# A change to a kernel

A Trainium2 kernel in Tile. Each change is traced through the code before it is run; then its result is given, and at the end why.

## The reference

~~~python
import math
import jax, jax.numpy as jnp
from jax import lax
import numpy as np
D_MODEL = 1024
BATCH = 1
SEQ = 1024
DEPTH = 2
CHUNK = 64
N_A_LAYERS = DEPTH // 2
N_B_LAYERS = DEPTH - N_A_LAYERS
RET_HEADS = 8
RET_QK_DIM = D_MODEL // RET_HEADS
RET_V_DIM = 2 * RET_QK_DIM
RET_QK_WIDTH = RET_HEADS * RET_QK_DIM
RET_WIDTH = RET_HEADS * RET_V_DIM
RET_IN_WIDTH = 2 * RET_QK_WIDTH + 2 * RET_WIDTH
DIFF_HEADS = 8
DIFF_HEAD_DIM = D_MODEL // (2 * DIFF_HEADS)
DIFF_V_DIM = 2 * DIFF_HEAD_DIM
DIFF_QK_WIDTH = DIFF_HEADS * 2 * DIFF_HEAD_DIM
DIFF_WIDTH = DIFF_HEADS * DIFF_V_DIM
DIFF_IN_WIDTH = DIFF_QK_WIDTH + DIFF_WIDTH
KV_WIDTH = DIFF_QK_WIDTH + DIFF_WIDTH
ROPE_THETA = 10000.0
Q_BLOCK = 128
EPS = 1e-6
kernel_name = "yoco_retention_diffattn_sandwich"
def rmsnorm(x, g):
    xf = x.astype(jnp.float32)
    y = xf * lax.rsqrt(jnp.mean(xf * xf, axis=-1, keepdims=True) + EPS)
    return (y * g.astype(jnp.float32)).astype(x.dtype)
def rope(x):
    s, dim = x.shape[1], x.shape[-1]
    half = dim // 2
    inv = ROPE_THETA ** (-jnp.arange(half, dtype=jnp.float32) / half)
    ang = jnp.arange(s, dtype=jnp.float32)[:, None] * inv[None, :]
    shape = (1, s) + (1,) * (x.ndim - 3) + (half,)
    cos = jnp.cos(ang).reshape(shape)
    sin = jnp.sin(ang).reshape(shape)
    xf = x.astype(jnp.float32)
    x1, x2 = xf[..., :half], xf[..., half:]
    return jnp.concatenate([x1 * cos - x2 * sin, x1 * sin + x2 * cos], axis=-1).astype(x.dtype)
def retention(q, k, v):
    b, s, h, dk = q.shape
    dv = v.shape[-1]
    n = s // CHUNK
    log_gamma = jnp.log1p(-jnp.exp2(-5.0 - jnp.arange(h, dtype=jnp.float32)))
    pos = jnp.arange(CHUNK, dtype=jnp.float32)
    diff = pos[:, None] - pos[None, :]
    decay_mask = jnp.where(diff[None] >= 0,
                           jnp.exp(jnp.maximum(diff, 0.0)[None] * log_gamma[:, None, None]),
                           0.0)
    q_decay = jnp.exp((pos[None, :] + 1.0) * log_gamma[:, None])[:, :, None]
    k_decay = jnp.exp((CHUNK - 1.0 - pos[None, :]) * log_gamma[:, None])[:, :, None]
    chunk_decay = jnp.exp(CHUNK * log_gamma)[None, :, None, None]
    def to_chunks(t):
        return t.astype(jnp.float32).reshape(b, n, CHUNK, h, t.shape[-1]).transpose(1, 0, 3, 2, 4)
    qc = to_chunks(q)
    kc = to_chunks(k) * (dk ** -0.5)
    vc = to_chunks(v)
    scores = jnp.einsum('nbhid,nbhjd->nbhij', qc, kc) * decay_mask[None, None]
    intra = jnp.einsum('nbhij,nbhje->nbhie', scores, vc)
    def step(state, inp):
        q_i, k_i, v_i = inp
        inter = jnp.einsum('bhcd,bhde->bhce', q_i * q_decay, state)
        state = state * chunk_decay + jnp.einsum('bhcd,bhce->bhde', k_i * k_decay, v_i)
        return state, inter
    state0 = jnp.zeros((b, h, dk, dv), jnp.float32)
    _, inter = lax.scan(step, state0, (qc, kc, vc))
    o = (intra + inter).transpose(1, 0, 3, 2, 4).reshape(b, s, h, dv)
    mu = jnp.mean(o, axis=-1, keepdims=True)
    var = jnp.mean(jnp.square(o - mu), axis=-1, keepdims=True)
    return (o - mu) * lax.rsqrt(var + EPS)
def diff_attention(q, k, v, lam):
    b, s, h, _, dh = q.shape
    dv = v.shape[-1]
    nblk = s // Q_BLOCK
    scale = dh ** -0.5
    qb = q.reshape(b, nblk, Q_BLOCK, h, 2, dh).transpose(1, 0, 2, 3, 4, 5)
    kf = k.astype(jnp.float32)
    vf = v.astype(jnp.float32)
    key_chunk = jnp.arange(s) // CHUNK
    neg = jnp.finfo(jnp.float32).min
    def block(args):
        q_i, i = args
        q_chunk = (i * Q_BLOCK + jnp.arange(Q_BLOCK)) // CHUNK
        mask = key_chunk[None, :] <= q_chunk[:, None]
        sc = jnp.einsum('bqhtd,bkhtd->bhtqk', q_i.astype(jnp.float32), kf) * scale
        p = jax.nn.softmax(jnp.where(mask, sc, neg), axis=-1)
        w = p[:, :, 0] - lam * p[:, :, 1]
        return jnp.einsum('bhqk,bkhe->bqhe', w, vf)
    out = lax.map(block, (qb, jnp.arange(nblk)))
    return out.transpose(1, 0, 2, 3, 4).reshape(b, s, h, dv)
def setup_inputs(seed: int = 0) -> dict:
    key = jax.random.key(seed)
    ks = jax.random.split(key, 16)
    f32 = jnp.float32
    def nrm(k, shape, scale):
        return jax.random.normal(k, shape, f32) * scale
    return {
        "x": nrm(ks[0], (BATCH, SEQ, D_MODEL), 1.0),
        "pre_norm": 1.0 + nrm(ks[1], (DEPTH, D_MODEL), 0.02),
        "post_norm": 1.0 + nrm(ks[2], (DEPTH, D_MODEL), 0.02),
        "w_in_a": nrm(ks[3], (N_A_LAYERS, D_MODEL, RET_IN_WIDTH), D_MODEL ** -0.5),
        "w_out_a": nrm(ks[4], (N_A_LAYERS, RET_WIDTH, D_MODEL), RET_WIDTH ** -0.5),
        "kv_norm": 1.0 + nrm(ks[5], (D_MODEL,), 0.02),
        "w_kv": nrm(ks[6], (D_MODEL, KV_WIDTH), D_MODEL ** -0.5),
        "w_in_b": nrm(ks[7], (N_B_LAYERS, D_MODEL, DIFF_IN_WIDTH), D_MODEL ** -0.5),
        "lam_q1": nrm(ks[8], (N_B_LAYERS, DIFF_HEAD_DIM), 0.1),
        "lam_k1": nrm(ks[9], (N_B_LAYERS, DIFF_HEAD_DIM), 0.1),
        "lam_q2": nrm(ks[10], (N_B_LAYERS, DIFF_HEAD_DIM), 0.1),
        "lam_k2": nrm(ks[11], (N_B_LAYERS, DIFF_HEAD_DIM), 0.1),
        "sub_norm_b": 1.0 + nrm(ks[12], (N_B_LAYERS, DIFF_V_DIM), 0.02),
        "w_out_b": nrm(ks[13], (N_B_LAYERS, DIFF_WIDTH, D_MODEL), DIFF_WIDTH ** -0.5),
    }
def reference(x, pre_norm, post_norm, w_in_a, w_out_a, kv_norm, w_kv, w_in_b,
              lam_q1, lam_k1, lam_q2, lam_k2, sub_norm_b, w_out_b):
    b, s, _ = x.shape
    k_shared = None
    v_shared = None
    for layer in range(DEPTH):
        h = rmsnorm(x, pre_norm[layer])
        if layer < N_A_LAYERS:
            proj = h @ w_in_a[layer]
            q = proj[..., :RET_QK_WIDTH].reshape(b, s, RET_HEADS, RET_QK_DIM)
            k = proj[..., RET_QK_WIDTH:2 * RET_QK_WIDTH].reshape(b, s, RET_HEADS, RET_QK_DIM)
            v = proj[..., 2 * RET_QK_WIDTH:2 * RET_QK_WIDTH + RET_WIDTH].reshape(b, s, RET_HEADS, RET_V_DIM)
            gate = proj[..., 2 * RET_QK_WIDTH + RET_WIDTH:]
            o = retention(rope(q), rope(k), v).reshape(b, s, RET_WIDTH)
            y = (o.astype(x.dtype) * jax.nn.silu(gate)) @ w_out_a[layer]
        else:
            j = layer - N_A_LAYERS
            if k_shared is None:
                kv = rmsnorm(x, kv_norm) @ w_kv
                k_shared = rope(kv[..., :DIFF_QK_WIDTH].reshape(b, s, DIFF_HEADS, 2, DIFF_HEAD_DIM))
                v_shared = kv[..., DIFF_QK_WIDTH:].reshape(b, s, DIFF_HEADS, DIFF_V_DIM)
            lambda_init = 0.8 - 0.6 * math.exp(-0.3 * layer)
            lam = (jnp.exp(jnp.sum(lam_q1[j].astype(jnp.float32) * lam_k1[j].astype(jnp.float32)))
                   - jnp.exp(jnp.sum(lam_q2[j].astype(jnp.float32) * lam_k2[j].astype(jnp.float32)))
                   + lambda_init)
            proj = h @ w_in_b[layer - N_A_LAYERS]
            q = rope(proj[..., :DIFF_QK_WIDTH].reshape(b, s, DIFF_HEADS, 2, DIFF_HEAD_DIM))
            gate = proj[..., DIFF_QK_WIDTH:]
            o = diff_attention(q, k_shared, v_shared, lam)
            o = rmsnorm(o, sub_norm_b[j]) * (1.0 - lambda_init)
            o = o.reshape(b, s, DIFF_WIDTH).astype(x.dtype)
            y = (o * jax.nn.silu(gate)) @ w_out_b[j]
        x = x + rmsnorm(y, post_norm[layer])
    return x
_drawn_inputs = setup_inputs
def setup_inputs(seed=0):
    import zlib
    import numpy as np
    out = dict(_drawn_inputs(seed))
    spreads = {}
    factors = {'kv_norm': 3.019, 'lam_k1': 8.0, 'lam_q2': 8.0, 'sub_norm_b': 5.363}
    for name, (base, spread) in spreads.items():
        noise = np.random.default_rng([zlib.crc32(name.encode()), seed]).standard_normal(out[name].shape)
        drawn = base * np.exp(spread * noise) if base else spread * noise
        out[name] = __import__('jax').numpy.asarray(drawn.astype(out[name].dtype))
    for name, factor in factors.items():
        out[name] = (out[name] * factor).astype(out[name].dtype)
    return out
~~~

## The kernel

This version passes the check below.

~~~python
import math
from contextlib import ExitStack
import numpy as np
import concourse.bass as bass
import concourse.tile as tile
from concourse import mybir
from concourse._compat import with_exitstack
from concourse.masks import make_identity
F32 = mybir.dt.float32
F32R = mybir.dt.float32r
AF = mybir.ActivationFunctionType
ALU = mybir.AluOpType
AX = mybir.AxisListType
P = 128
D = 1024
S = 1024
NC = S // P
NS = D // P
H = 8
DV = 256
EPS = 1e-6
LAM_INIT = 0.8 - 0.6 * math.exp(-0.3 * 1)
NEG = -3.0e38
def f32(ap):
    return ap.bitcast(F32)
@with_exitstack
def yoco_kernel(ctx: ExitStack, tc: tile.TileContext, a: dict):
    nc = tc.nc
    const = ctx.enter_context(tc.tile_pool(name="const", bufs=1))
    sb = ctx.enter_context(tc.tile_pool(name="sb", bufs=1))
    dram = ctx.enter_context(tc.tile_pool(name="dram", bufs=1, space=bass.MemoryType.DRAM))
    psum = ctx.enter_context(tc.tile_pool(name="psum", bufs=1, space=bass.MemoryType.PSUM))
    ogd = dram.tile([S, 2 * D], F32, name="ogd")
    y0d = dram.tile([S, D], F32, name="y0d")
    x2d = dram.tile([S, D], F32, name="x2d")
    og2d = dram.tile([S, D], F32, name="og2d")
    qd = dram.tile([H, 4, 64, S], F32, name="qd")
    kd = dram.tile([H, 2, 2, 64, S], F32, name="kd")
    vd = dram.tile([S, D], F32, name="vd")
    gd = dram.tile([S, D], F32, name="gd")
    uid = iter(range(1 << 30))
    BUFS = {"x": 4, "w": 12, "wa": 8, "st": 5, "k": 6, "m": 48, "u": 2}
    def sbuf(tag, shape, dt, nm):
        return sb.tile(shape, dt, name=f"{nm}_{next(uid)}", tag=tag, bufs=BUFS[tag])
    def xt(shape, nm, dt=F32R):
        return sbuf("x", shape, dt, nm)
    def wt(shape, nm, dt=F32R):
        return sbuf("w", shape, dt, nm)
    def wta(shape, nm, dt=F32R):
        return sbuf("wa", shape, dt, nm)
    def st_(shape, nm):
        return sbuf("st", shape, F32, nm)
    def kt(shape, nm, dt=F32):
        return sbuf("k", shape, dt, nm)
    def sm(n):
        return sbuf("m", [P, n], F32, "m")
    PB = {"g": 2, "s2": 2, "s": 1, "po": 1}
    def ps(tag, n=512):
        return psum.tile([P, n], F32, name=f"p{tag}_{next(uid)}", tag=tag, bufs=PB[tag])
    gains = const.tile([P, 25], F32, name="gains")
    g_pre0, g_pre1, g_kv, g_sub = gains[:, 0:8], gains[:, 8:16], gains[:, 16:24], gains[:, 24:25]
    ident = const.tile([P, P], F32, name="ident")
    mhalf = const.tile([P, 4], F32, name="mhalf")
    rstd = const.tile([P, NC], F32, name="rstd")
    avec = const.tile([P, NC, H], F32, name="avec")
    svec = const.tile([P, NC, H], F32, name="svec")
    s2vec = const.tile([P, NC, H], F32, name="s2vec")
    dvs = const.tile([P, 2, H], F32, name="dvs")
    mask = const.tile([P, P], F32, name="mask")
    def split(hi, lo, src, scale=None):
        if scale is None:
            nc.scalar.activation(hi, src, AF.Copy)
            nc.vector.tensor_tensor(out=lo, in0=src, in1=f32(hi), op=ALU.subtract)
        else:
            nc.scalar.activation(hi, src, AF.Copy, scale=scale)
            nc.vector.scalar_tensor_tensor(
                out=lo, in0=src, scalar=scale, in1=f32(hi), op0=ALU.mult, op1=ALU.subtract
            )
    def mm3(out, ops, first=True, last=True):
        n = 3 * len(ops)
        i = 0
        for lh, ll, rh, rl in ops:
            for l, r in ((lh, rh), (lh, rl), (ll, rh)):
                nc.tensor.matmul(out, l, r, start=(first and i == 0), stop=(last and i == n - 1))
                i += 1
    def rsqrt(out, in_, mul, add, n=1):
        t = sm(n)
        nc.vector.tensor_scalar(out=t, in0=in_, scalar1=mul, scalar2=add, op0=ALU.mult, op1=ALU.add)
        nc.gpsimd.tensor_tensor(out=out, in0=t, in1=mhalf[:, 0:n], op=ALU.pow)
    tabA = const.tile([P, 2 * S], F32, name="tabA", tag="tab")
    cosA = tabA[:, 0 : NC * 64].rearrange("p (c d) -> p c d", c=NC)
    ssinA = tabA[:, NC * 64 : NC * 192].rearrange("p (c e d) -> p c e d", c=NC, e=2)
    xT = [[xt([P, NS, 512], f"xT{th}{hl}") for hl in range(2)] for th in range(2)]
    def load_x(c, parts=1):
        th, o = c // 4, (c % 4) * P
        n = NS // parts
        st = st_([P, NS, P], "stx")
        for i in range(parts):
            sl = slice(i * n, (i + 1) * n)
            nc.sync.dma_start(st[:, sl], a["xT"][c, :, sl])
            split(xT[th][0][:, sl, o : o + P], xT[th][1][:, sl, o : o + P], st[:, sl])
    def stats_x(c):
        xr = st_([P, D], "xr")
        nc.sync.dma_start(xr, a["x"][c * P : (c + 1) * P, :])
        junk = kt([P, D], "junk")
        ssq = sm(1)
        nc.scalar.activation(junk, xr, AF.Square, accum_out=ssq)
        r = rstd[:, c : c + 1]
        rsqrt(r, ssq, 1.0 / D, EPS)
        nc.vector.tensor_scalar(out=avec[:, c, :], in0=dvs[:, 0, :], scalar1=r, scalar2=r, op0=ALU.mult, op1=ALU.mult)
        nc.vector.tensor_scalar(out=svec[:, c, :], in0=dvs[:, 1, :], scalar1=r, scalar2=None, op0=ALU.mult)
        nc.vector.tensor_tensor(out=s2vec[:, c, :], in0=svec[:, c, :], in1=svec[:, c, :], op=ALU.mult)
    def load_qkv(h, s, tiles):
        w = wt([P, 2, 512], f"wq{h}{s}")
        tiles.append(w)
        st = st_([P, 512], "stw")
        nc.sync.dma_start(st, a["wa"][h, s, :, 0:512])
        split(w[:, 0, :], w[:, 1, :], st, g_pre0[:, s : s + 1])
    def load_gate(h, s, tiles):
        w = wta([P, 2, 2, 256], f"wg{h}{s}")
        st = st_([P, 2, 256], "stg")
        nc.sync.dma_start(st, a["wa"][h, s : s + 2, :, 512:768].rearrange("s p c -> p s c"))
        for i in range(2):
            split(w[:, i, 0], w[:, i, 1], st[:, i], g_pre0[:, s + i : s + i + 1])
            tiles.append(w[:, i])
    def load_wa(h):
        wq, wg = [], []
        for s in range(NS):
            load_qkv(h, s, wq)
            if s % 2 == 1:
                load_gate(h, s - 1, wg)
        return wq, wg
    nc.sync.dma_start(gains, a["gains"])
    load_x(0, parts=2)
    wq, wg = [], []
    load_qkv(0, 0, wq)
    load_qkv(0, 1, wq)
    load_x(1)
    for s in range(2, NS):
        load_qkv(0, s, wq)
    make_identity(nc, ident)
    nc.vector.memset(mhalf, -0.5)
    nc.sync.dma_start(dvs, a["dvs"])
    nc.sync.dma_start(cosA, a["cosA"])
    nc.sync.dma_start(ssinA, a["ssinA"])
    stats_x(0)
    for s in range(0, NS, 2):
        load_gate(0, s, wg)
    nc.sync.dma_start(mask, a["mask"])
    load_x(2)
    stats_x(1)
    w_next = (wq, wg)
    def xs(c, s):
        th, o = c // 4, (c % 4) * P
        return xT[th][0][:, s, o : o + P], xT[th][1][:, s, o : o + P]
    def gemm_qkv(pqs, wq, slabs):
        for s in slabs:
            for c, pq in pqs:
                mm3(pq, [(*xs(c, s), wq[s][:, 0, :], wq[s][:, 1, :])], s == 0, s == NS - 1)
    def rotate(u):
        c = u["c"]
        pq, pp, wg = u["pq"], u["pp"], u["wg"]
        a1 = kt([P, 1024], "a1")
        r1, r2 = kt([P, 1024], "r1", F32R), kt([P, 768], "r2", F32R)
        t1, t2, qk, og = (a1[:, i * 256 : i * 256 + 256] for i in range(4))
        u.update(qk=qk, qkT=t1, sc=t2[:, 0:P], og=og)
        u["v"] = r1[:, 0:512].rearrange("p (a d) -> p a d", a=2)
        u["us"] = r1[:, 512:1024].rearrange("p (a d) -> p a d", a=2)
        u["kk"], u["qq"], u["ss"] = (r2[:, i * 256 : i * 256 + 256].rearrange("p (a d) -> p a d", a=2) for i in range(3))
        q4 = pq[:, 0:256].rearrange("p (f e d) -> p f e d", f=2, e=2)
        o4 = lambda t: t.rearrange("p (e f d) -> p f e d", e=2, f=2)
        cb = cosA[:, c, :].unsqueeze(1).unsqueeze(1).to_broadcast([P, 2, 2, 64])
        snb = ssinA[:, c].unsqueeze(2).to_broadcast([P, 2, 2, 64])
        nc.vector.tensor_tensor(out=o4(t1), in0=q4, in1=cb, op=ALU.mult)
        nc.vector.tensor_tensor(out=o4(t2), in0=q4[:, ::-1], in1=snb, op=ALU.mult)
        nc.gpsimd.tensor_tensor(out=qk, in0=t1, in1=t2, op=ALU.add)
        split(u["v"][:, 0, :], u["v"][:, 1, :], pq[:, 256:512], avec[:, c, u["h"] : u["h"] + 1])
    def gate_and_transpose(u):
        c, qk, qkT = u["c"], u["qk"], u["qkT"]
        pgt = u["pp"][:, 0:256]
        mm3(pgt, [(*xs(c, s), u["wg"][s][:, 0, :], u["wg"][s][:, 1, :]) for s in range(NS)])
        pt = ps("s", 256)
        nc.tensor.transpose(pt[:, 0:P], qk[:, 0:P], ident)
        nc.tensor.transpose(pt[:, P:256], qk[:, P:256], ident)
        nc.scalar.activation(qkT, pt, AF.Copy)
        nc.scalar.activation(u["og"], pgt, AF.Silu, scale=rstd[:, c : c + 1])
        if c < NC - 1:
            kk = u["kk"]
            nc.scalar.activation(kk[:, 0, :], qk[:, P:256], AF.Copy)
            nc.gpsimd.tensor_tensor(out=kk[:, 1, :], in0=qk[:, P:256], in1=f32(kk[:, 0, :]), op=ALU.subtract)
        if c > 0:
            qq = u["qq"]
            nc.scalar.activation(qq[:, 0, :], qkT[:, 0:P], AF.Copy)
            nc.gpsimd.tensor_tensor(out=qq[:, 1, :], in0=qkT[:, 0:P], in1=f32(qq[:, 0, :]), op=ALU.subtract)
    def score(u):
        qkT, sc, ss = u["qkT"], u["sc"], u["ss"]
        pS = ps("po", P)
        nc.tensor.matmul(pS, qkT[:, P:256], qkT[:, 0:P], start=True, stop=True)
        nc.vector.tensor_tensor(out=sc, in0=pS, in1=mask, op=ALU.mult)
        nc.scalar.activation(ss[:, 0, :], sc, AF.Copy)
        nc.vector.tensor_tensor(out=ss[:, 1, :], in0=sc, in1=f32(ss[:, 0, :]), op=ALU.subtract)
    state = {}
    def combine(u):
        h, c = u["h"], u["c"]
        v, us, kk, qq, ss, og = (u[x] for x in ("v", "us", "kk", "qq", "ss", "og"))
        g128 = (1.0 - 2.0 ** (-5.0 - h)) ** P
        pU, pk = u["pp"][:, 512:768], u["pp"][:, 768:1024]
        U = state.get("U")
        ops = [(ss[:, 0, :], ss[:, 1, :], v[:, 0, :], v[:, 1, :])]
        if c > 0:
            nc.scalar.activation(us[:, 0, :], U, AF.Copy, scale=g128)
            nc.vector.scalar_tensor_tensor(
                out=us[:, 1, :], in0=U, scalar=g128, in1=f32(us[:, 0, :]), op0=ALU.mult, op1=ALU.subtract
            )
            ops.append((qq[:, 0, :], qq[:, 1, :], us[:, 0, :], us[:, 1, :]))
        mm3(pU, ops)
        if c < NC - 1:
            mm3(pk, [(kk[:, 0, :], kk[:, 1, :], v[:, 0, :], v[:, 1, :])])
            Un = sbuf("u", [P, 256], F32, "U")
            if c == 0:
                nc.vector.tensor_copy(Un, pk)
            else:
                nc.vector.scalar_tensor_tensor(out=Un, in0=U, scalar=g128, in1=pk, op0=ALU.mult, op1=ALU.add)
            state["U"] = Un
        st6, mv, r = sm(6), sm(2), sm(1)
        nc.vector.bn_stats(st6, pU)
        nc.vector.bn_aggr(mv, st6)
        rsqrt(r, mv[:, 1:2], s2vec[:, c, h : h + 1], EPS)
        nc.vector.scalar_tensor_tensor(out=og, in0=pU, scalar=mv[:, 0:1], in1=og, op0=ALU.subtract, op1=ALU.mult)
        nc.vector.tensor_scalar(
            out=og, in0=og, scalar1=r, scalar2=svec[:, c, h : h + 1], op0=ALU.mult, op1=ALU.mult
        )
        nc.sync.dma_start(ogd[c * P : (c + 1) * P, h * DV : (h + 1) * DV], og)
    prev = None
    early = [ps("g"), ps("g")]
    gemm_qkv(list(enumerate(early)), w_next[0], range(NS))
    for i in range(H * NC):
        h, c = divmod(i, NC)
        if c == 0:
            wq, wg = w_next
        u = {"h": h, "c": c, "wg": wg, "pp": ps("s2", 1024)}
        u["pq"] = early[i] if i < 2 else ps("g")
        if i >= 2:
            gemm_qkv([(c, u["pq"])], wq, range(0, NS // 2))
        if prev:
            score(prev)
        if i >= 2:
            gemm_qkv([(c, u["pq"])], wq, range(NS // 2, NS))
        rotate(u)
        if prev:
            combine(prev)
        gate_and_transpose(u)
        prev = u
        if h == 0 and c + 2 < NC:
            if c + 3 < NC:
                load_x(c + 3)
            stats_x(c + 2)
        if c == (1 if h else 5) and h + 1 < H:
            w_next = load_wa(h + 1)
    score(prev)
    combine(prev)
    def load_wo(src, f, gain, hi, lo):
        st = st_([P, D], "sto")
        nc.sync.dma_start(st, src[f * P : (f + 1) * P, :])
        split(hi, lo, st, gain)
        return hi, lo
    def transposed(dst_h, dst_l, src):
        for q in range(2):
            pt = ps("s2", 512)
            for j in range(4):
                f = q * 4 + j
                nc.tensor.transpose(pt[:, j * P : (j + 1) * P], src[:, f * P : (f + 1) * P], ident)
            pv = pt.rearrange("p (j q) -> p j q", j=4)
            split(dst_h[:, q * 4 : q * 4 + 4, :], dst_l[:, q * 4 : q * 4 + 4, :], pv)
    def run(steps, lags):
        for i in range(NC + max(lags)):
            for f, lag in zip(steps, lags):
                if 0 <= i - lag < NC:
                    f(i - lag)
    gp0 = const.tile([P, D], F32, name="gp0", tag="gp")
    nc.sync.dma_start(gp0, a["post"][0:1, :].to_broadcast([P, D]))
    xw = [xt([P, 4, D], f"xw{hl}") for hl in range(2)]
    wo0 = [load_wo(a["woa"], f, None, xw[0][:, f, :], xw[1][:, f, :]) for f in range(4)]
    wo0 += [load_wo(a["woa"], f, None, wta([P, D], "woh"), wta([P, D], "wol")) for f in range(4, 8)]
    wo1 = []
    x2T = []
    T = {}
    def prep(grp, t):
        og = st_([P, D], "og")
        nc.sync.dma_start(og, ogd[t * P : (t + 1) * P, grp * D : (grp + 1) * D])
        oh, ol = kt([P, NS, P], "oh", F32R), kt([P, NS, P], "ol", F32R)
        transposed(oh, ol, og)
        T[t] = [og, oh, ol]
    def gemm0(t):
        og, oh, ol = T.pop(t)
        y = kt([P, D], "y")
        for hf in range(2):
            py = ps("g")
            cs = slice(hf * 512, hf * 512 + 512)
            mm3(py, [(oh[:, f, :], ol[:, f, :], wo0[f][0][:, cs], wo0[f][1][:, cs]) for f in range(8)])
            nc.scalar.activation(y[:, cs], py, AF.Copy)
        nc.sync.dma_start(y0d[t * P : (t + 1) * P, :], y)
        f = 8 + t
        wtag = wt if t < 6 else wta
        wo1.append(load_wo(a["woa"], f, None, wtag([P, D], "woh"), wtag([P, D], "wol")))
    def gemm1(t):
        ts_ = slice(t * P, (t + 1) * P)
        og, oh, ol = T[t]
        y = kt([P, D], "y")
        nc.sync.dma_start(y, y0d[ts_, :])
        xr = st_([P, D], "xr")
        nc.sync.dma_start(xr, a["x"][ts_, :])
        for hf in range(2):
            py = ps("g")
            cs = slice(hf * 512, hf * 512 + 512)
            mm3(py, [(oh[:, f, :], ol[:, f, :], wo1[f][0][:, cs], wo1[f][1][:, cs]) for f in range(8)])
            nc.vector.tensor_tensor(out=y[:, cs], in0=py, in1=y[:, cs], op=ALU.add)
        ssq, r = sm(1), sm(1)
        nc.scalar.activation(og, y, AF.Square, accum_out=ssq)
        rsqrt(r, ssq, 1.0 / D, EPS)
        nc.vector.scalar_tensor_tensor(out=y, in0=y, scalar=r, in1=gp0, op0=ALU.mult, op1=ALU.mult)
        nc.vector.tensor_tensor(out=xr, in0=y, in1=xr, op=ALU.add)
        nc.sync.dma_start(x2d[ts_, :], xr)
        ssq2, r2 = sm(1), sm(1)
        nc.scalar.activation(og, xr, AF.Square, accum_out=ssq2)
        rsqrt(r2, ssq2, 1.0 / D, EPS)
        nc.scalar.activation(y, xr, AF.Copy, scale=r2)
        T[t] = y
    def fin1(t):
        th, o = t // 4, (t % 4) * P
        if t % 4 == 0:
            x2T.append([xt([P, NS, 512], f"x2T{th}{hl}") for hl in range(2)])
        transposed(x2T[th][0][:, :, o : o + P], x2T[th][1][:, :, o : o + P], T.pop(t))
    run([lambda t: prep(0, t), gemm0], [0, 1])
    run([lambda t: prep(1, t), gemm1, fin1], [0, 1, 2])
    tabB = const.tile([P, 2 * S], F32, name="tabB", tag="tab")
    cosB, sinB = tabB[:, 0:S], tabB[:, S:]
    nc.sync.dma_start(cosB, a["cosB"])
    nc.sync.dma_start(sinB, a["sinB"])
    gp = const.tile([P, D], F32, name="gp1", tag="gp")
    def project(th):
        tk = slice(th * 512, th * 512 + 512)
        xh, xl = x2T[th]
        for p in range(4):
            for X in range(2):
                gain = g_pre1 if X == 0 else g_kv
                wb = []
                for s in range(NS):
                    st = st_([P, 512], "stb")
                    nc.sync.dma_start(st, a["wb"][X, p, s])
                    w = wt([P, 2, 512], f"wb{X}{p}{s}")
                    split(w[:, 0, :], w[:, 1, :], st, gain[:, s : s + 1])
                    wb.append(w)
                pab = []
                for half in range(2):
                    cs = slice(half * P, half * P + P)
                    pp = ps("g")
                    mm3(pp, [(wb[s][:, 0, cs], wb[s][:, 1, cs], xh[:, s, :], xl[:, s, :]) for s in range(NS)])
                    pab.append(pp)
                    yield 5.2
                pA, pB = pab
                scale = 0.125 if X == 0 else 1.0
                ta, tb = kt([P, 2, 512], "ta"), kt([P, 2, 512], "tb")
                for dst, src, tab in ((ta[:, 0], pA, cosB), (tb[:, 0], pA, sinB), (ta[:, 1], pB, sinB), (tb[:, 1], pB, cosB)):
                    nc.vector.scalar_tensor_tensor(
                        out=dst, in0=src, scalar=scale, in1=tab[:, tk], op0=ALU.mult, op1=ALU.mult
                    )
                nc.gpsimd.tensor_tensor(out=ta[:, 0], in0=ta[:, 0], in1=ta[:, 1], op=ALU.subtract)
                nc.gpsimd.tensor_tensor(out=tb[:, 0], in0=tb[:, 0], in1=tb[:, 1], op=ALU.add)
                for half, yy in enumerate((ta[:, 0], tb[:, 0])):
                    yhl = kt([P, 2, 512], "yhl", F32R)
                    split(yhl[:, 0], yhl[:, 1], yy)
                    r0 = half * 32
                    for hl in range(2):
                        for t in range(2):
                            rows = f32(yhl)[t * 64 : t * 64 + 64, hl, :]
                            if X == 0:
                                slot = 2 * t + (hl if t == 0 else 1 - hl)
                                dst = qd[2 * p : 2 * p + 2, slot, r0 : r0 + 32, tk]
                            else:
                                dst = kd[2 * p : 2 * p + 2, hl, t, r0 : r0 + 32, tk]
                            nc.sync.dma_start(dst, rows)
                vg = kt([P, 4, 256], "vg")
                for j in range(4):
                    c = th * 4 + j
                    js = slice(j * P, j * P + P)
                    pv = ps("g", 256)
                    mm3(pv, [(xh[:, s, js], xl[:, s, js], wb[s][:, 0, 256:], wb[s][:, 1, 256:]) for s in range(NS)])
                    if X == 1:
                        nc.vector.tensor_copy(vg[:, j], pv)
                    elif th == 0:
                        nc.scalar.activation(vg[:, j], pv, AF.Silu)
                    else:
                        nc.scalar.activation(vg[:, j], pv, AF.Copy)
                    yield 2.6
                dst = (gd if X == 0 else vd)[tk, p * 256 : p * 256 + 256].rearrange("(j q) e -> q j e", j=4)
                nc.sync.dma_start(dst, vg)
    nlam = const.tile([P, 1], F32, name="nlam")
    gsub = const.tile([P, 1], F32, name="gsub")
    def lambdas():
        lam = st_([P, 256], "lam")
        nc.sync.dma_start(lam, a["lam"].to_broadcast([P, 256]))
        le = sm(2)
        lp = st_([P, 2, 64], "lp")
        lv = lam.rearrange("p (a b d) -> p a b d", a=2, b=2)
        nc.vector.tensor_tensor(out=lp, in0=lv[:, :, 0, :], in1=lv[:, :, 1, :], op=ALU.mult)
        nc.vector.tensor_reduce(out=le, in_=lp, axis=AX.X, op=ALU.add)
        nc.scalar.activation(le, le, AF.Exp)
        nc.vector.tensor_tensor(out=nlam, in0=le[:, 1:2], in1=le[:, 0:1], op=ALU.subtract)
        nc.vector.tensor_scalar(out=nlam, in0=nlam, scalar1=-LAM_INIT, scalar2=None, op0=ALU.add)
        nc.vector.tensor_scalar(out=gsub, in0=g_sub, scalar1=1.0 - LAM_INIT, scalar2=None, op0=ALU.mult)
    arena = []
    def load_head(h, th):
        tk = slice(th * 512, th * 512 + 512)
        hs = slice(h * P, h * P + P)
        nt = 512 * (th + 1)
        q = wta([P, 2, 512], "q")
        nc.sync.dma_start(f32(q), qd[h, :, :, tk].rearrange("(t s) d k -> (s d) t k", t=2))
        if th == 0:
            kh = wta([P, 2, 512], "kh")
            kht = [kh[:, 0], kh[:, 1]]
            src = kd[h, 0, :, :, 0:nt].rearrange("t d k -> d t k")
            nc.sync.dma_start(f32(kh)[0:64], src)
            nc.sync.dma_start(f32(kh)[64:128], src)
            kv = wta([P, 2, 512], "kv")
            kl, v = kv[:, 0], f32(kv)[:, 1].rearrange("p (c e) -> p c e", c=4)
        else:
            kht = [wta([P, S], "kh"), wta([P, S], "kh")]
            for t in range(2):
                nc.sync.dma_start(f32(kht[t])[0:64], kd[h, 0, t])
                nc.sync.dma_start(f32(kht[t])[64:128], kd[h, 0, t])
            kl = wta([P, S], "kl")
            v = wta([P, NC, P], "v", F32)
        nc.sync.dma_start(f32(kl), kd[h, 1, :, :, 0:nt].rearrange("t d k -> (t d) k"))
        nc.sync.dma_start(v, vd[0:nt, hs].rearrange("(c p) e -> p c e", p=P))
        g = None
        if th == 0:
            g = wta([P, 4, P], "gt", F32)
            nc.sync.dma_start(g, gd[tk, hs].rearrange("(c p) e -> p c e", p=P))
        return q, kht, kl, v, g, sm(4), sm(4)
    def scores(n, j, th, hd):
        q, kht, kl, v, g, sq, r = hd
        nk = (th * 4 + j + 1) * P
        qs = slice(j * P, (j + 1) * P)
        nm, s_, rc, cf = sm(2), sm(2), sm(2), sm(1)
        Ps = [arena[0][:, n % 2 * 2 + t] for t in range(2)]
        for t in range(2):
            sc = ps("s2", 1024)
            rows = slice(t * 64, t * 64 + 64)
            for c0 in range(0, nk, 512):
                cs = slice(c0, min(nk, c0 + 512))
                nc.tensor.matmul(sc[:, cs], q[:, t, qs], kht[t][:, cs], start=True, stop=False)
                nc.tensor.matmul(sc[:, cs], q[rows, t, qs], kl[rows, cs], start=False, stop=True)
            nc.vector.memset(sc[0:64, nk - 64 : nk], NEG)
            nc.vector.tensor_reduce(out=nm[:, t : t + 1], in_=sc[:, :nk], axis=AX.X, op=ALU.max, negate=True)
            nc.scalar.activation(Ps[t][:, :nk], sc[:, :nk], AF.Exp, bias=nm[:, t : t + 1], accum_out=s_[:, t : t + 1])
        nc.vector.reciprocal(rc, s_)
        nc.vector.tensor_scalar(out=cf, in0=s_[:, 0:1], scalar1=rc[:, 1:2], scalar2=nlam, op0=ALU.mult, op1=ALU.mult)
        w = Ps[0]
        nc.vector.scalar_tensor_tensor(
            out=w[:, :nk], in0=Ps[1][:, :nk], scalar=cf, in1=w[:, :nk], op0=ALU.mult, op1=ALU.add
        )
        return w, rc
    def values(n, h, j, th, hd, w, rc):
        q, kht, kl, v, g, sq, r = hd
        b = th * 4 + j
        wT = arena[1][:, n % 2]
        ob = arena[1][:, 2 + n // 4 % 2].rearrange("p (o j e) -> p o j e", o=2, j=4)
        for k0 in range(0, b + 1, 4):
            kn = min(4, b + 1 - k0)
            pt = ps("s")
            for i in range(kn):
                nc.tensor.transpose(pt[:, i * P : (i + 1) * P], w[:, (k0 + i) * P : (k0 + i + 1) * P], ident)
            nc.scalar.activation(wT[:, k0 * P : (k0 + kn) * P], pt[:, : kn * P], AF.Copy)
        po = ps("po", P)
        for kb in range(b + 1):
            nc.tensor.matmul(po, wT[:, kb * P : (kb + 1) * P], v[:, kb, :], start=(kb == 0), stop=(kb == b))
        o = ob[:, 0, j]
        nc.scalar.activation(o, po, AF.Copy, scale=rc[:, 0:1])
        nc.scalar.activation(ob[:, 1, j], o, AF.Square, accum_out=sq[:, j : j + 1])
        last = th == 1 and h == H - 1
        if not last and j < 3:
            return
        j0, j1 = (j, j + 1) if last else (0, 4)
        m = j1 - j0
        rsqrt(r[:, j0:j1], sq[:, j0:j1], 1.0 / P, EPS, m)
        o, w_ = ob[:, 0, j0:j1], ob[:, 1, j0:j1]
        rb = r[:, j0:j1].unsqueeze(2).to_broadcast([P, m, P])
        if th == 0:
            nc.gpsimd.tensor_tensor(out=o, in0=o, in1=g[:, j0:j1], op=ALU.mult)
        nc.gpsimd.tensor_tensor(out=w_, in0=o, in1=rb, op=ALU.mult)
        t0 = th * 512
        dst = og2d[t0 + j0 * P : t0 + j1 * P, h * P : h * P + P].rearrange("(c p) e -> p c e", p=P)
        nc.sync.dma_start(dst, w_)
    def attention(units):
        prev = None
        n = 0
        for h, th in units:
            hd = load_head(h, th)
            for j in range(4):
                w, rc = scores(n, j, th, hd)
                if prev:
                    values(*prev)
                prev = (n, h, j, th, hd, w, rc)
                n += 1
                yield 0.55 * (th * 4 + j + 1)
        values(*prev)
    wob = []
    gp1 = const.tile([P, D], F32, name="gp1", tag="gp")
    def load_wob():
        nc.sync.dma_start(gp1, a["post"][1:2, :].to_broadcast([P, D]))
        t = [xt([P, 4, D], f"wob{hl}") for hl in range(2)]
        for f in range(4):
            wob.append(load_wo(a["wob"], f, gsub, t[0][:, f, :], t[1][:, f, :]))
        for f in range(4, 8):
            wob.append(load_wo(a["wob"], f, gsub, wt([P, D], "wobh"), wt([P, D], "wobl")))
    def out_prep(t):
        ts_ = slice(t * P, (t + 1) * P)
        og = st_([P, D], "og")
        nc.sync.dma_start(og, og2d[ts_, :])
        if t >= 4:
            g = st_([P, D], "g")
            nc.sync.dma_start(g, gd[ts_, :])
            nc.scalar.activation(g, g, AF.Silu)
            nc.vector.tensor_tensor(out=og, in0=og, in1=g, op=ALU.mult)
        oh, ol = kt([P, NS, P], "oh", F32R), kt([P, NS, P], "ol", F32R)
        for q in range(2):
            pt = ps("s")
            for j in range(4):
                f = q * 4 + j
                nc.tensor.transpose(pt[:, j * P : (j + 1) * P], og[:, f * P : (f + 1) * P], ident)
            pv = pt.rearrange("p (j q) -> p j q", j=4)
            split(oh[:, q * 4 : q * 4 + 4, :], ol[:, q * 4 : q * 4 + 4, :], pv)
        T[t] = oh, ol
    def out_gemm(t):
        ts_ = slice(t * P, (t + 1) * P)
        oh, ol = T.pop(t)
        y = kt([P, D], "y")
        xr = st_([P, D], "xr")
        nc.sync.dma_start(xr, x2d[ts_, :])
        sq2, sq, r = sm(2), sm(1), sm(1)
        junk = kt([P, 512], "junk")
        for hf in range(2):
            cs = slice(hf * 512, hf * 512 + 512)
            py = ps("g")
            mm3(py, [(oh[:, f, :], ol[:, f, :], wob[f][0][:, cs], wob[f][1][:, cs]) for f in range(8)])
            nc.scalar.activation(junk, py, AF.Square, accum_out=sq2[:, hf : hf + 1])
            nc.vector.tensor_tensor(out=y[:, cs], in0=py, in1=gp1[:, cs], op=ALU.mult)
            yield 5.6
        nc.vector.tensor_tensor(out=sq, in0=sq2[:, 0:1], in1=sq2[:, 1:2], op=ALU.add)
        rsqrt(r, sq, 1.0 / D, EPS)
        for hf in range(2):
            cs = slice(hf * 512, hf * 512 + 512)
            nc.vector.scalar_tensor_tensor(out=y[:, cs], in0=y[:, cs], scalar=r, in1=xr[:, cs], op0=ALU.mult, op1=ALU.add)
            nc.sync.dma_start(a["out"][ts_, cs], y[:, cs])
    def out_proj(ts):
        ts = list(ts)
        out_prep(ts[0])
        for i, t in enumerate(ts):
            if i + 1 < len(ts):
                out_prep(ts[i + 1])
            yield from out_gemm(t)
    def weave(main, side, ratio, steps=1 << 30):
        credit = 0.0
        for c in main:
            credit += c * ratio
            while credit > 0 and steps > 0:
                v = next(side, None)
                if v is None:
                    break
                credit -= v
                steps -= 1
    for _ in project(0):
        pass
    lambdas()
    arena += [xt([P, 4, S], f"arena{i}", F32) for i in range(2)]
    att = attention([(h, 0) for h in range(H)] + [(h, 1) for h in range(H)])
    weave(project(1), att, 0.63)
    load_wob()
    outs = out_proj(range(NC))
    weave(att, outs, 0.5, 6)
    for _ in outs:
        pass
def _constants():
    f = np.float32
    tok = np.arange(S, dtype=f)
    def table(half):
        inv = np.power(f(10000.0), -np.arange(half, dtype=f) / f(half))
        ang = tok[:, None] * inv[None, :]
        return np.cos(ang), np.sin(ang)
    c, s = table(64)
    cosA = np.ascontiguousarray(c.reshape(NC, P, 64).transpose(1, 0, 2))
    s = s.reshape(NC, P, 64).transpose(1, 0, 2)
    ssinA = np.ascontiguousarray(np.stack([-s, s], axis=2))
    c, s = table(32)
    cosB = np.ascontiguousarray(np.tile(c.T, (4, 1)))
    sinB = np.ascontiguousarray(np.tile(s.T, (4, 1)))
    lg = np.log1p(-np.exp2(-5.0 - np.arange(H)))
    pos = np.arange(P)[:, None] + 1.0
    dvs = np.stack([np.exp(-pos * lg[None, :]) * P**-0.5, np.exp(pos * lg[None, :])], axis=1)
    mask = (np.arange(P)[None, :] >= np.arange(P)[:, None]).astype(f)
    return {
        "cosA": cosA.astype(f),
        "ssinA": ssinA.astype(f),
        "cosB": cosB.astype(f),
        "sinB": sinB.astype(f),
        "dvs": np.ascontiguousarray(dvs).astype(f),
        "mask": mask,
    }
def _layout(i):
    x = np.asarray(i["x"])[0]
    xT = x.reshape(NC, P, NS, P).transpose(0, 3, 2, 1)
    w = np.asarray(i["w_in_a"])[0]
    q = w[:, 0:1024].reshape(D, H, 2, 64)
    k = w[:, 1024:2048].reshape(D, H, 2, 64)
    qk = np.stack([q, k], axis=3)
    v = w[:, 2048:4096].reshape(D, H, DV)
    g = w[:, 4096:6144].reshape(D, H, DV)
    wa = np.concatenate([qk.reshape(D, H, 256), v, g], axis=2)
    wa = wa.reshape(NS, P, H, 768).transpose(2, 0, 1, 3)
    wi = np.asarray(i["w_in_b"])[0]
    wkv = np.asarray(i["w_kv"])
    def rot(m):
        m = m.reshape(D, 4, 2, 2, 2, 32)
        return m.transpose(0, 1, 4, 3, 2, 5).reshape(D, 4, 256)
    wb = np.stack([np.concatenate([rot(m[:, :1024]), m[:, 1024:].reshape(D, 4, 256)], axis=2) for m in (wi, wkv)])
    wb = wb.reshape(2, NS, P, 4, 512).transpose(0, 3, 1, 2, 4)
    pre = np.asarray(i["pre_norm"])
    cols = [pre[0].reshape(NS, P).T, pre[1].reshape(NS, P).T, np.asarray(i["kv_norm"]).reshape(NS, P).T]
    cols.append(np.asarray(i["sub_norm_b"]).reshape(P, 1))
    lam = [np.asarray(i[k]).reshape(1, 64) for k in ("lam_q1", "lam_k1", "lam_q2", "lam_k2")]
    return {
        "x": x,
        "xT": xT,
        "wa": wa,
        "woa": np.asarray(i["w_out_a"])[0],
        "wb": wb,
        "wob": np.asarray(i["w_out_b"])[0],
        "gains": np.concatenate(cols, axis=1),
        "post": np.asarray(i["post_norm"]),
        "lam": np.concatenate(lam, axis=1),
    }
def kernel(**inputs):
    import concourse.bacc as bacc
    from concourse.bass_utils import run_bass_kernel_spmd
    host = {**_layout(inputs), **_constants()}
    nc = bacc.Bacc("TRN2", target_bir_lowering=False, num_devices=1)
    arrays, aps = {}, {}
    for name, v in host.items():
        v = np.ascontiguousarray(v)
        arrays[f"in_{name}"] = v
        aps[name] = nc.dram_tensor(f"in_{name}", v.shape, mybir.dt.from_np(v.dtype), kind="ExternalInput").ap()
    aps["out"] = nc.dram_tensor("out_0", (S, D), F32, kind="ExternalOutput").ap()
    with tile.TileContext(nc) as tc:
        yoco_kernel(tc, aps)
    r = run_bass_kernel_spmd(nc, [arrays], core_ids=[0])
    return np.asarray(r.results[0]["out_0"]).reshape(1, S, D)
~~~

## The check

Each version is built for the chip and then run in the instruction-level simulator with its race detector on. The run must end, and the outputs must be finite and agree with the reference within bounds. A version can fail by a data race, a semaphore race, a deadlock, NaN or inf, wrong values, a read of memory that it has not written, or a refusal by the build. The simulator fills memory that was never written with NaN and refuses most reads of bytes that still belong to an earlier tile. Tile gives a tile its slot at its first write; tiles of one tag take their slots in the order in which the code first writes them, while other ready work may be reordered; a deadlock over slots is found when the kernel is built. The race detector takes semaphore waits and drains, with what follows from them, as order. Queue order serves between TensorE's matmuls and transposes, except in the row-tile case below; on another engine it does not order a compute instruction's write after an earlier compute instruction's read, whatever the distance. It also counts as data races, when nothing orders them, two engines on one PSUM bank and 32-partition quadrant, reads included; two matmuls from different row tiles of one tiling mode into one bank and quadrant; and two Pool instructions in which different Q7 cores both read or both write the same 16 partitions, the cores being counted from each operand's start partition. A wait on an engine's compute instruction covers its earlier compute instructions. Most reads of SBUF or PSUM bytes last written under another tensor's name are refused, padding included.

## Change 1, to the kernel above

~~~diff
--- before.py
+++ after.py
@@ -338,6 +338,7 @@
     nc.sync.dma_start(cosB, a["cosB"])
     nc.sync.dma_start(sinB, a["sinB"])
     gp = const.tile([P, D], F32, name="gp1", tag="gp")
+    projected = set()
     def project(th):
         tk = slice(th * 512, th * 512 + 512)
         xh, xl = x2T[th]
@@ -395,6 +396,7 @@
                     yield 2.6
                 dst = (gd if X == 0 else vd)[tk, p * 256 : p * 256 + 256].rearrange("(j q) e -> q j e", j=4)
                 nc.sync.dma_start(dst, vg)
+            projected.add((th, p))
     nlam = const.tile([P, 1], F32, name="nlam")
     gsub = const.tile([P, 1], F32, name="gsub")
     def lambdas():
@@ -496,6 +498,8 @@
         prev = None
         n = 0
         for h, th in units:
+            while (th, h // 2) not in projected:
+                yield None
             hd = load_head(h, th)
             for j in range(4):
                 w, rc = scores(n, j, th, hd)
@@ -510,10 +514,12 @@
     def load_wob():
         nc.sync.dma_start(gp1, a["post"][1:2, :].to_broadcast([P, D]))
         t = [xt([P, 4, D], f"wob{hl}") for hl in range(2)]
-        for f in range(4):
-            wob.append(load_wo(a["wob"], f, gsub, t[0][:, f, :], t[1][:, f, :]))
-        for f in range(4, 8):
-            wob.append(load_wo(a["wob"], f, gsub, wt([P, D], "wobh"), wt([P, D], "wobl")))
+        for f in range(8):
+            if f < 4:
+                wob.append(load_wo(a["wob"], f, gsub, t[0][:, f, :], t[1][:, f, :]))
+            else:
+                wob.append(load_wo(a["wob"], f, gsub, wt([P, D], "wobh"), wt([P, D], "wobl")))
+            yield 1.0
     def out_prep(t):
         ts_ = slice(t * P, (t + 1) * P)
         og = st_([P, D], "og")
@@ -560,6 +566,9 @@
             if i + 1 < len(ts):
                 out_prep(ts[i + 1])
             yield from out_gemm(t)
+    def chain(*gens):
+        for g in gens:
+            yield from g
     def weave(main, side, ratio, steps=1 << 30):
         credit = 0.0
         for c in main:
@@ -567,6 +576,7 @@
             while credit > 0 and steps > 0:
                 v = next(side, None)
                 if v is None:
+                    credit = 0.0
                     break
                 credit -= v
                 steps -= 1
@@ -575,10 +585,9 @@
     lambdas()
     arena += [xt([P, 4, S], f"arena{i}", F32) for i in range(2)]
     att = attention([(h, 0) for h in range(H)] + [(h, 1) for h in range(H)])
-    weave(project(1), att, 0.63)
-    load_wob()
+    weave(project(1), att, 0.8)
     outs = out_proj(range(NC))
-    weave(att, outs, 0.5, 6)
+    weave(att, chain(load_wob(), outs), 0.8, 8 + 6)
     for _ in outs:
         pass
 def _constants():
~~~

### Trace

1. The diff, hunk by hunk.
 - `projected = set()`: a Python set, no memory.
 - `projected.add((th, p))`: runs after both X passes of group p in `project`.
 - `while (th, h // 2) not in projected: yield None` in `attention`: gates `load_head`, which reads DRAM `qd`, `kd`, `vd`, `gd`.
 - `load_wob` becomes a generator of eight yields of 1.0. It touches `gp1` (tag "gp"), two "x" tiles, eight "w" tiles and "st" staging.
 - `chain(*gens)`: delegates with `yield from`.
 - `weave`: `credit = 0.0` when the side gives None.
 - Main: ratio 0.63 to 0.8, then `weave(att, chain(load_wob(), outs), 0.8, 8 + 6)`, followed by the unchanged `for _ in outs`.

2. Is `projected` complete enough for each head? The DMAs to `qd`/`kd` of group p cover `2 * p : 2 * p + 2`, so heads 2p and 2p+1, and `vd`/`gd` columns `p * 256 : p * 256 + 256` are heads 2p and 2p+1 at 128 each. `h // 2` is that p. The add stands after the X loop, hence after both passes' last `nc.sync.dma_start(dst, vg)`. For th = 0 `project(0)` is exhausted before `attention` is first advanced. A gated head is therefore traced after its writers, and Tile records the DRAM dependencies. This closes on the `while` line.

3. Can the gate put None into `credit += c * ratio` when `att` is main? That would be a TypeError. The first `weave` iterates `project(1)` to exhaustion, so the code after its last yield runs and `(1, 3)` is in the set. In the second weave every gate is open on the first test. A generator suspended at `yield None` retests the condition on resumption. Closed.

4. How far does attention go in the first weave? Each (p, X) yields 2 × 5.2 + 4 × 2.6 = 20.8, so 41.6 per p and 166.4 in all; times 0.8 is 133.1. The th = 0 units cost 0.55 × (1+2+3+4) = 5.5 a head, 44 for eight. A th = 1 head costs 0.55 × (5+6+7+8) = 14.3.
 - After p = 0, credit is 33.3, still in th = 0.
 - After p = 1, 66.6, that is 22.6 into th = 1: heads 0 and 1, which p = 0 allows.
 - After p = 2, 99.8, that is 55.8: heads 0 to 3.
 - At the end up to 89, but heads 6 and 7 need `(1, 3)`, which is added only after the last yield. Attention stops at the gate after 85.8.
 About 28.6 of attention, heads 6 and 7, is left.

5. Slots in the first weave. `arena` takes two "x" slots beside the two of `x2T[1]`; `bufs` is 4. A th = 1 head uses five of eight "wa" slots (`q`, two `kh`, `kl`, `v`). When the next head loads, three are free, and the older `q`, `kht`, `kl` have had their last `scores` reader traced, so slots come free without needing the new head. No "wa" tile is taken by `project`. No cycle appears.

6. Slots for the lazy `load_wob`. The two "x" tiles need those of `x2T[1]`, whose last readers are in the finished `project(1)`. The eight "w" tiles out of 12 follow the finished `wb` tiles. "st" tiles of 4 KiB per partition are consumed by the `split` that follows. Attention uses no "w" or "st" tile. Sizes per tag are unchanged, so space does not grow. `gp1` is written by the first `next`, before any reader in `out_gemm`. Closed.

7. Is `wob` full before `out_gemm` reads `wob[f]` for f up to 7? By hand, second weave, attention yields 2.75, 3.3, 3.85, 4.4 twice, times 0.8:
 - +2.2: three loads, credit -0.8.
 - +2.64: two loads, -0.16.
 - +3.08: three loads, -0.08. Eight loads done.
 - +3.52: `load_wob` ends, `outs` makes its first step (`out_prep(0)`, `out_prep(1)`, gemm 0 half 0), 3.44 - 5.6 = -2.16.
 - +2.2: credit 0.04, second step (gemm 0 half 1), -5.56.
 - +2.64: -2.92, none.
 - +3.08: 0.16, third step (rest of gemm 0 with its two output DMAs, `out_prep(2)`, gemm 1 half 0), -5.44.
 - +3.52: -1.92, none. Attention then ends with `values(*prev)`.
 `wob` is full in time, since `chain` finishes `load_wob` first.

8. Do the early output steps read unfinished `og2d` rows? Three steps prepare t = 0, 1, 2. Those rows are th = 0, written for all heads long before in trace order. The limit of 14 would allow t = 3 at most. No th = 1 row is read early. Closed.

9. What happens to `outs` after the second weave? The chain generator is suspended inside `yield from g` with g being `outs`, after 11 steps of a possible 24. The only reference to it is the argument `side` of `weave`. When `weave` returns, that reference is dropped and Python closes the suspended generator. Closing a generator suspended in `yield from` closes the inner generator as well: GeneratorExit goes through `chain` into `out_proj`, and through its own `yield from out_gemm(t)` into `out_gemm(1)`, which stops at `yield 5.6`. No code catches it, and closing raises nothing outside.

10. Is `outs` still usable, since the main code holds its name? The name keeps the object alive, but it is already closed, so `for _ in outs: pass` ends with zero trips. Before the change, `outs` went to `weave` directly and was only suspended. Here the remainder is lost: gemm 1 half 1 and its stores, and t = 2 to 7.

11. What reaches `a["out"]`? Only `nc.sync.dma_start(a["out"][ts_, cs], y[:, cs])` writes it, and it was traced for t = 0 alone. Rows 0 to 127 are stored; rows 128 to 1023 of `out_0` get no instruction. Even if the step counts were off by a few, the cap of 14 leaves at most part of t = 2 stored. No instruction on the chip reads the missing rows, so no on-chip read is refused. Tiles left without readers (`T[2]`, the halves of `y` and `xr` for t = 1) create no wait by anything else, so the build has no cycle from them.

12. Weighing. Gating, slots, load order and early rows all close. The certain fault is Python generator closing: seven eighths of the output is never written. The simulator holds NaN in memory never written, so the host should fetch `out_0` with NaN in rows 128 onwards. Zeros in the output buffer would make this wrong values instead, but the stated fill points to NaN.

Verdict before the run: it produces NaN or inf (chance of passing: 3 in 100).

### Result

The version produced NaN or inf.

~~~text
output 0 (1, 1024, 1024): relative error nan (under 2e-2 is asked for); farthest at (0, 128, 0): nan for -0.3348134160041809; 917504 of 1048576 elements are not finite
~~~

## Trying a fix

Step 9 found it: dropping `chain` closes `outs`. The message fits: the 917504 non-finite values are 896 rows of 1024, starting at row 128. The repair must let the final loop drain the generator that `weave` leaves suspended, so `outs` has to name the chain itself.

~~~diff
--- before.py
+++ after.py
@@ -587,6 +587,6 @@
     att = attention([(h, 0) for h in range(H)] + [(h, 1) for h in range(H)])
     weave(project(1), att, 0.8)
-    outs = out_proj(range(NC))
-    weave(att, chain(load_wob(), outs), 0.8, 8 + 6)
+    outs = chain(load_wob(), out_proj(range(NC)))
+    weave(att, outs, 0.8, 8 + 6)
     for _ in outs:
         pass
~~~

The name `outs` keeps the suspended chain alive after `weave`, so the final loop resumes gemm 1 at its second half and traces t = 2 to 7. Sizes, gating and the limit of 14 stay. Tiles of t = 1 live across the rest of attention, which takes no "k", "st" or "w" slot. The remaining risk is a slot wait or race in the newly traced part; the slot counts leave room for it. Chance of passing: 93 in 100.

The patched version passed the check.

The run confirms that the final loop now emits the missing steps; the patched version was not run on a chip. The patch cures the fault, adds no order and gives up no part of the change. "`outs` has to name the chain itself" is too strong: `chain` could loop over `g` and yield each value, which leaves `outs`, still named outside, suspended and not closed.

## Why change 1 failed

The rule that decides the case is Python's: closing a generator suspended in `yield from` closes the one it delegates to, even if another name still holds that one. The NaN itself comes from the check's fill. A chip would be harmed too, since no instruction writes those rows, whatever they then held (not run).

The trace in hindsight. The real cause was reached: step 9 decided it, with step 10 showing that the later loop is empty.

Step 11 is false in "the cap of 14 leaves at most part of t = 2 stored". Six output steps end at the second `yield 5.6` of `out_gemm(2)`, and the stores follow that yield, so at most t = 0 and t = 1 would be stored.

The result settles the choice left open in step 12 between NaN and zeros. The patched version's pass shows that gating, slots and load order hid no fault that the check catches.

To carry over. When a generator that is to be drained later is wrapped in a temporary delegating generator, check who still holds the wrapper: dropping it while it is suspended in `yield from` closes the inner one, and the instructions it had yet to emit are never built.
